# A change to a kernel

A Trainium2 kernel in raw Bass. Each change is traced through the code before it is run; then its result is given, and at the end why.

## The inputs

From the reference program:

~~~python
D_MODEL = 1024
BATCH = 1
SEQ = 1024
DEPTH = 1
N_META = 16
HEAD_DIM = 64
CONV_WIDTH = D_MODEL // 4
CONV_HEADS = CONV_WIDTH // HEAD_DIM
CONV_K = 3
POOL_WIDTH = D_MODEL // 4
POOL_WINDOWS = (2, 4, 8, 16)
N_POOL_GROUPS = len(POOL_WINDOWS)
PG = POOL_WIDTH // N_POOL_GROUPS
ATTN_WIDTH = D_MODEL // 2
ATTN_HEADS = ATTN_WIDTH // HEAD_DIM
MIX_WIDTH = CONV_WIDTH + POOL_WIDTH + ATTN_WIDTH
IN_WIDTH = 3 * CONV_WIDTH + POOL_WIDTH + 3 * ATTN_WIDTH
D_FF = 4 * D_MODEL
Q_BLOCK = 128
EPS = 1e-6
SPLITS = (CONV_WIDTH, 2 * CONV_WIDTH, 3 * CONV_WIDTH,
          3 * CONV_WIDTH + POOL_WIDTH,
          3 * CONV_WIDTH + POOL_WIDTH + ATTN_WIDTH,
          3 * CONV_WIDTH + POOL_WIDTH + 2 * ATTN_WIDTH)
kernel_name = "hybrid_conv_pool_stickbreak_trunk"
_drawn_inputs = setup_inputs
def setup_inputs(seed: int = 0) -> dict:
    key = jax.random.key(seed)
    ks = jax.random.split(key, 12)
    f32 = jnp.float32
    nrm = lambda k, s: jax.random.normal(k, s, f32)
    return {
        "x": nrm(ks[0], (BATCH, SEQ, D_MODEL)),
        "meta_tokens": nrm(ks[1], (N_META, D_MODEL)),
        "g_mix": 1.0 + 0.02 * nrm(ks[2], (DEPTH, D_MODEL)),
        "w_in": nrm(ks[3], (DEPTH, D_MODEL, IN_WIDTH)) * D_MODEL ** -0.5,
        "w_conv": nrm(ks[4], (DEPTH, CONV_K, CONV_WIDTH)) * CONV_K ** -0.5,
        "w_pool": nrm(ks[5], (DEPTH, N_POOL_GROUPS, PG, PG)) * PG ** -0.5,
        "pool_scale": 1.0 + 0.02 * nrm(ks[6], (DEPTH, POOL_WIDTH)),
        "w_out": nrm(ks[7], (DEPTH, MIX_WIDTH, D_MODEL)) * MIX_WIDTH ** -0.5,
        "g_mlp": 1.0 + 0.02 * nrm(ks[8], (DEPTH, D_MODEL)),
        "w_up": nrm(ks[9], (DEPTH, D_MODEL, D_FF)) * D_MODEL ** -0.5,
        "w_down": nrm(ks[10], (DEPTH, D_FF, D_MODEL)) * D_FF ** -0.5,
        "g_final": 1.0 + 0.02 * nrm(ks[11], (D_MODEL,)),
    }
def setup_inputs(seed=0):
    import zlib
    import numpy as np
    out = dict(_drawn_inputs(seed))
    spreads = {}
    factors = {'meta_tokens': 2.744,
     'g_mix': 2.988,
     'pool_scale': 31.506,
     'g_mlp': 13.403,
     'g_final': 7.973}
    for name, (base, spread) in spreads.items():
        noise = np.random.default_rng([zlib.crc32(name.encode()), seed]).standard_normal(out[name].shape)
        drawn = base * np.exp(spread * noise) if base else spread * noise
        out[name] = __import__('jax').numpy.asarray(drawn.astype(out[name].dtype))
    for name, factor in factors.items():
        out[name] = (out[name] * factor).astype(out[name].dtype)
    return out
~~~

## The kernel

This version passes the check below. Parts that the changes do not touch are left out, as marked.

~~~python
from contextlib import ExitStack
import concourse.bass as bass
from concourse import mybir
F32 = mybir.dt.float32
F32R = mybir.dt.float32r
BF16 = mybir.dt.bfloat16
ALU = mybir.AluOpType
ACT = mybir.ActivationFunctionType
P = 128
BANK = 512
EPS = 1e-6
MASKED = -float(2 ** 40)
CLAMP = -20.0
def trunk(nc, x, meta_tokens, g_mix, w_in, w_conv, w_pool, pool_scale, w_out, g_mlp, w_up, w_down, g_final, out):
    SEQ, D = x.shape[1], x.shape[2]
    N_META = meta_tokens.shape[0]
    L = N_META + SEQ
    CONV = w_conv.shape[2]
    PG = w_pool.shape[2]
    POOL = w_pool.shape[1] * PG
    MIX = w_out.shape[1]
    ATTN = MIX - CONV - POOL
    HD = 64
    D_FF = w_up.shape[2]
    KT = D // P
    KH = KT // 2
    NT = SEQ // P
    LP = 1044
    CH = LP // 3
    HEADS = ATTN // HD
    PAIRS = HEADS // 2
    FT = D_FF // P
    FC = FT // 2
    Q0, K0, V0 = 3 * CONV + POOL, 3 * CONV + POOL + ATTN, 3 * CONV + POOL + 2 * ATTN
    WINDOWS = (2, 4, 8, 16)
    assert w_in.shape[0] == 1 and x.shape[0] == 1 and D == 1024 and SEQ == 1024 and L <= LP and N_META == 16
    x_tok = x.rearrange("b (t p) d -> p (b t) d", p=P)
    out_tok = out.rearrange("b (t p) d -> p (b t) d", p=P)
# ... lines 39 to 42 left out
    KB = 1024
    base = -(-nc.sbuf_base // 64) * 64
    FEAT = base
# ... lines 46 to 52 left out
    CONST = R4B + (NT + 1) * ATTN * 4
    ROW = -(-4 * LP // 32) * 32
    def at(name, shape, dt, offset):
        return nc.alloc_sbuf_tensor_at(name, shape, dt, offset=offset)
# ... lines 57 to 109 left out
    scale_w = at("scale_w", [P, 2], F32, c + 2112)
    stats = at("stats", [P, 5, 32], F32, c + 2144)
    assert c + 2784 <= nc.sbuf_usable_end
    with ExitStack() as ctx:
        psum = ctx.enter_context(nc.psum_tensor("psum", [P, 8, BANK], F32))
        def sem(name):
            return ctx.enter_context(nc.semaphore(name))
        consts_made, small_loaded, pool_w_zeroed = sem("consts_made"), sem("small_loaded"), sem("pool_w_zeroed")
        x_loaded = [sem("x_loaded0"), sem("x_loaded1")]
        ss_ready, ms_ready, sd_ready, xn_ready = sem("ss_ready"), sem("ms_ready"), sem("sd_ready"), sem("xn_ready")
        x_turned, xt_hi_ready, xt_lo_ready = sem("x_turned"), sem("xt_hi_ready"), sem("xt_lo_ready")
        dve_step, pool_step = sem("dve_step"), sem("pool_step")
        win_loaded = [sem("win_loaded0"), sem("win_loaded1")]
        wv_loaded = [sem(f"wv_loaded{i}") for i in range(4)]
        wv_hi_ready, wv_lo_pool, wv_lo_dve = sem("wv_hi_ready"), sem("wv_lo_pool"), sem("wv_lo_dve")
        win_hi_ready, win_lo_ready = sem("win_hi_ready"), sem("win_lo_ready")
        v_ready, v_saved = sem("v_ready"), sem("v_saved")
        proj_ready, proj_free = sem("proj_ready"), [sem("proj_free0"), sem("proj_free1")]
        pooled_ready, pool_ready, mixed_ready = sem("pooled_ready"), sem("pool_ready"), sem("mixed_ready")
        k_hi_ready, q_hi_ready, qk_lo_ready, v_op_ready = (
            sem("k_hi_ready"), sem("q_hi_ready"), sem("qk_lo_ready"), sem("v_op_ready"))
        z_ready, z_saved, clamped, exp_ready, ln_ready, w_ready, f_ready, fbuf_free = (
            sem("z_ready"), sem("z_saved"), sem("clamped"), sem("exp_ready"), sem("ln_ready"), sem("w_ready"),
            sem("f_ready"), sem("fbuf_free"))
        turned, a_ready, ring_used, edge_used = sem("turned"), sem("a_ready"), sem("ring_used"), sem("edge_used")
        y_hi_ready, y_lo_ready = sem("y_hi_ready"), sem("y_lo_ready")
        raw_loaded = [sem(f"raw_loaded{i}") for i in range(4)]
        g_mix_loaded, h_loaded, g_mlp_loaded, g_final_loaded = sem("g_mix_loaded"), sem("h_loaded"), sem("g_mlp_loaded"), sem("g_final_loaded")
        w_hi_ready, w_lo_ready = sem("w_hi_ready"), sem("w_lo_ready")
        part_ready, h_added = sem("part_ready"), sem("h_added")
        ss2_ready, ms2_ready, sd2_ready, hn_ready, h_turned, ht_hi_ready, ht_lo_ready = (
            sem("ss2_ready"), sem("ms2_ready"), sem("sd2_ready"), sem("hn_ready"), sem("h_turned"),
            sem("ht_hi_ready"), sem("ht_lo_ready"))
        up_ready, relu_ready, square_ready, m_hi_ready, m_lo_ready = (
            sem("up_ready"), sem("relu_ready"), sem("square_ready"), sem("m_hi_ready"), sem("m_lo_ready"))
        down_ready, down_added = sem("down_ready"), sem("down_added")
        ss3_ready, ms3_ready, sd3_ready, o_made, stored = (
            sem("ss3_ready"), sem("ms3_ready"), sem("sd3_ready"), sem("o_made"), [sem("stored0"), sem("stored1")])
        Z_RING, F_RING, FBUF_RING, T_RING, W_RING, E_RING, Y_RING = 2, 4, 2, 4, 5, 2, 2
        M_RING, ADD_RING = 2, 4
        GROUPS = 2 * NT
        DOWN_RING = 2 * GROUPS
        late = [("pool", 3 * CONV), ("pool", 3 * CONV + P)]
        for j in range(CONV // P):
            late += [("cc", CONV + j * P), ("cx", 2 * CONV + j * P), ("cb", j * P)]
        FIRST_LATE = 2 * PAIRS
        WIN_RAW = 2
        WV = KT // 4
        N_TILES = FIRST_LATE + len(late)
        JOBS = NT // 2
        BODY = 2 * JOBS
        def chunks(q):
            n = N_META + P * (q + 1) + 2
            parts = -(-n // BANK)
            w = -(-n // parts)
            w += w % 2
            return [(i * w, min(w, n - i * w)) for i in range(parts)]
        def part_of(n):
            return n % JOBS
        def z_index(n, s):
            return sum(len(chunks(2 * part_of(i) + t)) for i in range(n + 1) for t in range(2 if i < n else s))
        Z_BODY = z_index(2 * JOBS, 0)
        def tiles(n):
            return part_of(n) + 2
        def tile_index(n):
            return sum(tiles(i) for i in range(n))
        def ring_index(n):
            return sum(tiles(i) - 1 for i in range(n))
        def keys(n, s):
            return N_META + P * (2 * part_of(n) + s + 1)
        T_BODY, RING_BODY = tile_index(BODY), ring_index(BODY)
        assert Z_BODY % 2 == 0 and T_BODY % 4 == 0 and RING_BODY % W_RING == 0
        def job_after(p, n, k):
            return (p, n + k) if n + k < BODY else (p + 1, n + k - BODY)
        def key_tiles(n, g):
            return [b for b in (2 * g - 2, 2 * g - 1) if b <= 2 * part_of(n)]
        RING_HEAD = RING_BODY // 2
        TURN0 = KT + 2 + 4
        def place(j, down, up):
            return 2 * j + down if up else j
        def slot(j, down, up):
            return (TURN0 + place(j, down, up)) % 4
        def rank(c, j, down, up):
            return c * 4 + (TURN0 + place(j, down, up))
        def loads(c, j, down, up):
            return c * 16 + 16 * ((TURN0 + place(j, down, up)) // 4 + 1)
        block = ctx.enter_context(nc.Block())
        @block.sync
        def _(sp):
            def load_x(t):
                if t >= 2:
                    sp.wait_ge(xn_ready, t - 1)
                if t == 0:
                    sp.dma_start(x_buf[0:N_META, 0, :], meta_tokens).then_inc(x_loaded[0], 16)
                else:
                    sp.dma_start(x_buf[:, t % 2, :], x_tok[:, t - 1, :]).then_inc(x_loaded[t % 2], 16)
            def load_win(n, col, free):
                sp.wait_ge(win_lo_ready, free)
                sp.dma_start(win_raw[:, n % 2], win_v[:, :, bass.ds(col, P)]).then_inc(win_loaded[n % 2], 16)
# ... lines 209 to 216 left out
            for j in range(CONV // P):
                sp.dma_start(conv_w[:, j, :], w_conv[0, :, j * P:(j + 1) * P].rearrange("t p -> p t"),
                             allow_slow_non_contiguous=True).then_inc(small_loaded, 16)
            sp.dma_start(scale_w[:], pool_scale.rearrange("a (j p) -> p (a j)", p=P),
                         allow_slow_non_contiguous=True).then_inc(small_loaded, 16)
            sp.wait_ge(pool_w_zeroed, 1)
            for g in range(len(WINDOWS)):
# ... lines 224 to 236 left out
            def load_raw(slot, src, free):
                if free is not None:
                    sp.wait_ge(w_lo_ready, free)
                dst = raw[:, slot, :]
                if len(src.shape) == 3:
                    dst = dst.rearrange("p (k n) -> p k n", k=KT)
                sp.dma_start(dst, src).then_inc(raw_loaded[slot], 16)
            for k in range(KT):
                load_raw(k % 4, wout_v[:, k, :], k - 3 if k >= 4 else None)
                if k == 3:
                    sp.wait_ge(y_lo_ready, PAIRS * BODY + Y_RING)
                    sp.dma_start(g_mlp_b[:], g_mlp[0].partition_broadcast(P)).then_inc(g_mlp_loaded, 16)
            for f in range(2):
                load_raw((KT + f) % 4, wup_v[:, :, f * P:(f + 1) * P], KT + f - 3)
            def turn(c, up):
                for j in range(2):
                    if up:
                        load_raw(slot(j, 0, up), wup_v[:, :, bass.ds(c * (2 * P) + (4 + j) * P, P)], rank(c, j, 0, up) - 3)
                    load_raw(slot(j, 1, up), wdown_v[:, bass.ds(c * 2 + (2 + j), 1), :].rearrange("p a n -> p (a n)"),
                             rank(c, j, 1, up) - 3)
            turn(-1, True)
            with sp.Fori(0, (FC - 2) // 2) as i:
                turn(i * 2, True)
                turn(i * 2 + 1, True)
            turn(FC - 2, False)
            sp.wait_ge(up_ready, FT)
# ... lines 263 to 269 left out
        def _(pool):
            nc.gpsimd.sem_inc(win_lo_ready, WIN_RAW)
            nc.gpsimd.memset(pool_w[:], 0.0).then_inc(pool_w_zeroed, 1)
            nc.gpsimd.memset(ident[:], 0.0).then_inc(consts_made, 1)
            nc.gpsimd.memset(ident_bf[:], 0.0).then_inc(consts_made, 1)
            nc.gpsimd.memset(mask_bf[:], 0.0).then_inc(consts_made, 1)
            pool.wait_ge(consts_made, 3)
            for eye in (ident, ident_bf):
                nc.gpsimd.affine_select(out=eye[:], in_=eye[:], compare_op=ALU.not_equal, fill=1.0, base=0,
                                        pattern=[[-1, P]], channel_multiplier=1).then_inc(consts_made, 1)
            nc.gpsimd.affine_select(out=mask_bf[:], in_=mask_bf[:], compare_op=ALU.is_gt, fill=MASKED, base=0,
                                    pattern=[[-1, P + 2]], channel_multiplier=1).then_inc(consts_made, 1)
            for half in (xt_hi, xt_lo):
                nc.gpsimd.memset(half[:, :, L:LP].bitcast(F32), 0.0).then_inc(consts_made, 1)
            nc.gpsimd.memset(v_all[:, 0, :], 0.0).then_inc(consts_made, 1)
            CONSTS = 9
            def split_win(n, slot):
                pool.wait_ge(win_hi_ready, n + 1)
                nc.gpsimd.tensor_tensor(win_lo[:, slot], win_raw[:, slot % 2], win_hi[:, slot].bitcast(F32),
                                        ALU.subtract).then_inc(win_lo_ready, 1)
            for i in (0, 2):
                pool.wait_ge(wv_hi_ready, i + 1)
                ks = slice(i * WV, (i + 1) * WV)
                nc.gpsimd.tensor_tensor(wv_lo[:, ks, :], wv_raw[:, ks, :], wv_hi[:, ks, :].bitcast(F32),
                                        ALU.subtract).then_inc(wv_lo_pool, 1)
            with pool.Fori(0, PAIRS // 2) as i:
                for j in range(4):
                    split_win(i * 4 + j, j)
            for n in range(FIRST_LATE, N_TILES):
                split_win(n, n % 4)
            pool.wait_ge(mixed_ready, 4)
            for head in range(HEADS):
                if head >= 2:
                    pool.wait_ge(ring_used, (head - 1) * RING_HEAD + W_RING)
                nc.gpsimd.tensor_copy(v_op[:, head % 2], v_all[:, :, head * HD:(head + 1) * HD]).then_inc(v_op_ready, 1)
            def split_raw(i, hi, lo, s):
                pool.wait_ge(w_hi_ready, i + 1)
                nc.gpsimd.tensor_tensor(lo, raw[:, s, :], hi.bitcast(F32), ALU.subtract).then_inc(w_lo_ready, 1)
            def flat(t, j):
                return t[:, j].rearrange("p k n -> p (k n)")
            for k in range(KT):
                split_raw(k, wo_hi[k // KH][:, k % KH, :], wo_lo[k // KH][:, k % KH, :], k % 4)
            for f in range(2):
                split_raw(KT + f, flat(up_hi, f), flat(up_lo, f), (KT + f) % 4)
            def turn(c, odd, up):
                for j in range(2):
                    pool.wait_ge(relu_ready, c * 2 + (3 + j + M_RING))
                    nc.gpsimd.tensor_tensor(m_f32[:, j, :], m_f32[:, j, :], m_f32[:, j, :],
                                            ALU.mult).then_inc(square_ready, 1)
                    if up:
                        split_raw(rank(c, j, 0, up), flat(up_hi, j), flat(up_lo, j), slot(j, 0, up))
                    d = 2 * (1 - odd) + j
                    split_raw(rank(c, j, 1, up), down_hi[:, d, :], down_lo[:, d, :], slot(j, 1, up))
            turn(-1, 1, True)
            with pool.Fori(0, (FC - 2) // 2) as i:
                turn(i * 2, 0, True)
                turn(i * 2 + 1, 1, True)
            turn(FC - 2, 0, False)
        @block.scalar
        def _(act):
            nc.scalar.sem_inc(z_saved, Z_RING)
            nc.scalar.sem_inc(a_ready, T_RING)
            nc.scalar.sem_inc(relu_ready, M_RING)
            def split_win(slot, loaded):
                act.wait_ge(win_loaded[slot % 2], loaded)
                nc.scalar.activation(win_hi[:, slot], win_raw[:, slot % 2], ACT.Copy).then_inc(win_hi_ready, 1)
            def square_sum(t):
                r = N_META if t == 0 else P
                act.wait_ge(x_loaded[t % 2], 16 * (t // 2 + 1))
                if t >= 1:
                    act.wait_ge(ss_ready, t)
                nc.scalar.activation(x_junk[0:r, :], x_buf[0:r, t % 2, :], ACT.Square,
                                     accum_out=stats[0:r, 0, t:t + 1]).then_inc(ss_ready, 1)
                act.wait_ge(ms_ready, t + 1)
                nc.scalar.activation(stats[0:r, 2, t:t + 1], stats[0:r, 1, t:t + 1], ACT.Sqrt).then_inc(sd_ready, 1)
            def turned_x(t):
                r, c0 = (N_META, 0) if t == 0 else (P, N_META + (t - 1) * P)
                b = 2 * (t % 2)
                return slice(c0, c0 + r), psum[:, b:b + 2, :].rearrange("p b (k n) -> p (b k) n", k=KH)[:, :, 0:r]
            def save_v(t):
                r = N_META if t == 0 else P
                act.wait_ge(v_ready, t + 1)
                nc.scalar.activation(v_all[0:r, t, :], psum[0:r, 6 + t % 2, :], ACT.Copy).then_inc(v_saved, 1)
            def split_wv(i):
                act.wait_ge(wv_loaded[i], 16)
                ks = slice(i * WV, (i + 1) * WV)
                nc.scalar.activation(wv_hi[:, ks, :], wv_raw[:, ks, :], ACT.Copy).then_inc(wv_hi_ready, 1)
            for t in range(NT + 2):
                if t <= NT:
                    square_sum(t)
                if t >= 1:
                    cols, ps = turned_x(t - 1)
                    act.wait_ge(x_turned, t)
                    nc.scalar.activation(xt_hi[:, :, cols], ps, ACT.Copy).then_inc(xt_hi_ready, 1)
                for i in ((), (0,), (1, 2), (3,))[t] if t < 4 else ():
                    split_wv(i)
                if t in (6, 7):
# ... lines 367 to 373 left out
            def save_proj(kind, i, s):
                if kind == "k":
                    nc.scalar.activation(k_all[:, i, :].rearrange("p (c n) -> p c n", c=3), psum[:, 3 * s:3 * s + 3, 0:CH],
                                         ACT.Copy).then_inc(proj_free[s], 1)
                else:
                    nc.scalar.activation(q_all[:, i, :], psum[:, 3 * s:3 * s + 2, :].rearrange("p b n -> p (b n)"),
                                         ACT.Copy, scale=HD ** -0.5).then_inc(proj_free[s], 1)
# ... lines 381 to 403 left out
            def k_prep(p, a):
                r = HD * a
                nc.scalar.activation(k_op[0:HD, a, :], k_all[r:r + HD, p, :], ACT.Copy).then_inc(k_hi_ready, 1)
            def save_z(p, n, s):
                i = z_index(n, s)
                act.wait_ge(f_ready, p * 2 * BODY + (2 * n + s + 1))
                for j, (c0, w) in enumerate(chunks(2 * part_of(n) + s)):
                    act.wait_ge(z_ready, p * Z_BODY + (i + j + 1))
                    nc.scalar.activation(zbuf[2 * (n % 2) + s][:, c0:c0 + w], psum[:, (i + j) % Z_RING, 0:w],
                                         ACT.Copy).then_inc(z_saved, 1)
            def softplus_z(p, n, s):
                N, f = keys(n, s), fbuf[2 * (n % 2) + s]
                i = p * 2 * BODY + (2 * n + s + 1)
                act.wait_ge(clamped, i)
                nc.scalar.activation(f[:, 0:N], f[:, 0:N], ACT.Exp, scale=-1.0).then_inc(exp_ready, 1)
                act.wait_ge(exp_ready, i)
                nc.scalar.activation(f[:, 0:N], f[:, 0:N], ACT.Ln, bias=1.0).then_inc(ln_ready, 1)
            def exp_a(p, n, g):
                i = tile_index(n) + g
                act.wait_ge(turned, p * T_BODY + (i + 1))
                if g == 0:
                    act.wait_ge(edge_used, p * BODY + (n + 1))
                    dst = a_edge[:, n % E_RING, :]
                else:
                    k = ring_index(n) + g - 1
                    act.wait_ge(ring_used, p * RING_BODY + (k + 1))
                    dst = a_ring[:, k % W_RING, 0:2 * P * len(key_tiles(n, g))]
                lo = P if g == 0 else 0
                nc.scalar.activation(dst, psum[:, 2 + i % T_RING, lo:lo + dst.shape[1]], ACT.Exp,
                                     scale=-1.0).then_inc(a_ready, 1)
            def slot_of(p, n, last):
                one, two = job_after(p, n, 0), job_after(p, n, 2)
                follows = n + 2 < BODY or not last
                for g in range(tiles(n)):
                    exp_a(*one, g)
                    if follows and g < 2:
                        save_z(*two, g)
                if follows:
                    softplus_z(*two, 0)
                    softplus_z(*two, 1)
                if n % JOBS == 2 and not last:
                    k_prep(p + 1, n // JOBS)
            nc.scalar.preload_act_table_set("natural_log_exp_and_others")
            act.wait_ge(mixed_ready, 4)
            k_prep(0, 0)
            for n in range(2):
                for s in range(2):
                    save_z(0, n, s)
                for s in range(2):
                    softplus_z(0, n, s)
            k_prep(0, 1)
            slot_of(0, 0, False)
            with act.Fori(0, PAIRS - 1) as p:
                for n in range(1, BODY + 1):
                    slot_of(p, n, False)
            for n in range(1, BODY):
                slot_of(PAIRS - 1, n, True)
            def split_raw(hi, s, loaded):
                act.wait_ge(raw_loaded[s], loaded)
                nc.scalar.activation(hi, raw[:, s, :], ACT.Copy).then_inc(w_hi_ready, 1)
            def flat(t, j):
                return t[:, j].rearrange("p k n -> p (k n)")
            act.wait_ge(y_lo_ready, PAIRS * BODY + Y_RING)
            for k in range(KT):
                split_raw(wo_hi[k // KH][:, k % KH, :], k % 4, 16 * (k // 4 + 1))
# ... lines 469 to 487 left out
            def turn(c, odd, up):
                for j in range(2):
                    act.wait_ge(up_ready, c * 2 + (3 + j))
                    act.wait_ge(m_lo_ready, c * 2 + (3 + j))
                    nc.scalar.activation(m_f32[:, j, :], psum[:, 2 * j:2 * j + 2, :].rearrange("p b n -> p (b n)"),
                                         ACT.Relu).then_inc(relu_ready, 1)
                    if up:
                        split_raw(flat(up_hi, j), slot(j, 0, up), loads(c, j, 0, up))
                    act.wait_ge(down_ready, c * GROUPS + DOWN_RING)
                    split_raw(down_hi[:, 2 * (1 - odd) + j, :], slot(j, 1, up), loads(c, j, 1, up))
            act.wait_ge(part_ready, GROUPS)
            turn(-1, 1, True)
            with act.Fori(0, (FC - 2) // 2) as i:
                turn(i * 2, 0, True)
                turn(i * 2 + 1, 1, True)
            turn(FC - 2, 0, False)
            for t in range(NT):
                act.wait_ge(down_added, (FC - 1) * GROUPS + 2 * t + 2 + ADD_RING)
# ... lines 506 to 512 left out
        def _(dve):
            nc.vector.sem_inc(proj_free[0], 1)
            nc.vector.sem_inc(proj_free[1], 1)
            nc.vector.sem_inc(f_ready, F_RING)
            nc.vector.sem_inc(y_lo_ready, Y_RING)
            nc.vector.sem_inc(m_lo_ready, M_RING)
            nc.vector.sem_inc(down_added, ADD_RING)
            steps = [0]
            def link(ins):
                steps[0] += 1
                ins.then_inc(dve_step, 1)
                dve.wait_ge(dve_step, steps[0])
            def norm(t):
                r = N_META if t == 0 else P
                dve.wait_ge(ss_ready, t + 1)
                nc.vector.tensor_scalar(stats[0:r, 1, t:t + 1], stats[0:r, 0, t:t + 1], 1.0 / D, EPS, ALU.mult,
                                        ALU.add).then_inc(ms_ready, 1)
                dve.wait_ge(sd_ready, t + 1)
                link(nc.vector.reciprocal(stats[0:r, 4, t:t + 1], stats[0:r, 2, t:t + 1]))
                if t >= 2:
                    dve.wait_ge(x_turned, t - 1)
                nc.vector.scalar_tensor_tensor(xn_buf[0:r, t % 2, :], x_buf[0:r, t % 2, :], stats[0:r, 4, t:t + 1],
                                               g_mix_b[0:r, :], ALU.mult, ALU.mult).then_inc(xn_ready, 1)
            def turned_x(t):
                r, c0 = (N_META, 0) if t == 0 else (P, N_META + (t - 1) * P)
                b = 2 * (t % 2)
                return slice(c0, c0 + r), psum[:, b:b + 2, :].rearrange("p b (k n) -> p (b k) n", k=KH)[:, :, 0:r]
# ... lines 540 to 575 left out
            for j in range(2):
# ... lines 577 to 582 left out
                for tap in range(3):
                    src = row_b[:, N_META - 2 + tap:N_META - 2 + tap + SEQ]
                    if tap == 0:
                        link(nc.vector.tensor_scalar(row_c[:, 0:SEQ], src, conv_w[:, j, 0:1], None, ALU.mult))
                    else:
                        link(nc.vector.scalar_tensor_tensor(row_c[:, 0:SEQ], src, conv_w[:, j, tap:tap + 1], row_c[:, 0:SEQ],
                                                            ALU.mult, ALU.add))
                n += 1
                dve.wait_ge(proj_ready, n + 1)
                nc.vector.tensor_tensor(row_d[:], psum[:, 3 * (n % 2):3 * (n % 2) + 2, :].rearrange("p b n -> p (b n)"),
                                        row_c[:, 0:SEQ], ALU.mult).then_inc(proj_free[n % 2], 1)
                dve.wait_ge(proj_free[n % 2], (n) // 2 + 2)
                link(nc.vector.tensor_copy(feat_hi[0][:, j, :], row_d[:]))
                nc.vector.tensor_tensor(feat_lo[0][:, j, :], row_d[:], feat_hi[0][:, j, :].bitcast(F32),
                                        ALU.subtract).then_inc(mixed_ready, 1)
            def qk_prep(p, a):
                r = HD * a
                dve.wait_ge(k_hi_ready, p * 2 + (a + 1))
                nc.vector.tensor_tensor(k_op[HD:P, a, :], k_all[r:r + HD, p, :], k_op[0:HD, a, :].bitcast(F32),
                                        ALU.subtract).then_inc(qk_lo_ready, 1)
                for o in (0, HD):
                    nc.vector.tensor_copy(q_hi[o:o + HD, a, :], q_all[r:r + HD, p, :]).then_inc(q_hi_ready, 1)
                dve.wait_ge(q_hi_ready, p * 4 + (2 * a + 1))
                nc.vector.tensor_tensor(q_lo[0:HD, a, :], q_all[r:r + HD, p, :], q_hi[0:HD, a, :].bitcast(F32),
                                        ALU.subtract).then_inc(qk_lo_ready, 1)
            def clamp(p, n, s):
                N, b = keys(n, s), 2 * (n % 2) + s
                dve.wait_ge(z_saved, p * Z_BODY + (z_index(n, s) + len(chunks(2 * part_of(n) + s)) + Z_RING))
                dve.wait_ge(fbuf_free, p * BODY + (n + 1))
                nc.vector.tensor_scalar(fbuf[b][:, 0:N], zbuf[b][:, 0:N], CLAMP, None,
                                        ALU.max).then_inc(clamped, 1)
            def log_sigmoid(p, n, s):
                N, b = keys(n, s), 2 * (n % 2) + s
                z, f = zbuf[b], fbuf[b]
                i = p * 2 * BODY + (2 * n + s + 1)
                dve.wait_ge(ln_ready, i)
                nc.vector.scalar_tensor_tensor(f[:, 0:N], f[:, 0:N], -1.0, z[:, 0:N], ALU.mult, ALU.min).then_inc(w_ready, 1)
            def scan(p, n, s):
                N, b = keys(n, s), 2 * (n % 2) + s
                z, f = zbuf[b], fbuf[b]
                i = p * 2 * BODY + (2 * n + s + 1)
                dve.wait_ge(w_ready, i)
                nc.vector.tensor_tensor_scan(f[:, 0:N][:, ::-1], z[:, 1:N + 1][:, ::-1], f[:, 0:N][:, ::-1], -MASKED,
                                             ALU.add, ALU.subtract).then_inc(f_ready, 1)
            def features(p, n):
                m, r = part_of(n), HD * (n // JOBS)
                y, cols = psum[0:HD, 6 + n % 2, 0:2 * P], slice(m * 2 * P, (m + 1) * 2 * P)
                hi = feat_hi[1][r:r + HD, p, cols]
                dve.wait_ge(ring_used, p * RING_BODY + (ring_index(n + 1) + W_RING))
                nc.vector.tensor_copy(hi, y).then_inc(y_hi_ready, 1)
                dve.wait_ge(y_hi_ready, p * BODY + (n + 1))
                nc.vector.tensor_tensor(feat_lo[1][r:r + HD, p, cols], y, hi.bitcast(F32), ALU.subtract).then_inc(y_lo_ready, 1)
            def slot_of(p, n, last):
                zero, one, two = job_after(p, n, 0), job_after(p, n, 1), job_after(p, n, 2)
                for s in range(2):
                    if n + 1 < BODY or not last:
                        log_sigmoid(*one, s)
                    if n + 2 < BODY or not last:
                        clamp(*two, s)
                    if n + 1 < BODY or not last:
                        scan(*one, s)
                if n > 0:
                    features(p, n - 1)
                if n % JOBS == 3 and not last:
                    qk_prep(p + 1, n // JOBS)
            qk_prep(0, 0)
            for n in range(2):
                for s in range(2):
                    clamp(0, n, s)
            for s in range(2):
                log_sigmoid(0, 0, s)
                scan(0, 0, s)
            qk_prep(0, 1)
            slot_of(0, 0, False)
            with dve.Fori(0, PAIRS - 1) as p:
                for n in range(1, BODY + 1):
                    slot_of(p, n, False)
            for n in range(1, BODY):
                slot_of(PAIRS - 1, n, True)
            features(PAIRS - 1, BODY - 1)
            def add_part(t):
                for j in range(2):
                    i = 2 * t + j
                    dve.wait_ge(part_ready, i + 1)
                    nc.vector.tensor_tensor(h[:, t, j * BANK:(j + 1) * BANK], psum[:, i % 8 if t < NT // 2 else i % 4, :],
                                            h[:, t, j * BANK:(j + 1) * BANK], ALU.add).then_inc(h_added, 1)
            dve.wait_ge(h_loaded, 16)
            dve.wait_ge(g_mlp_loaded, 16)
            for t in range(NT // 2):
                add_part(t)
            def norm_h(t):
                dve.wait_ge(ss2_ready, t + 1)
                nc.vector.tensor_scalar(stats[:, 1, 16 + t:17 + t], stats[:, 0, 16 + t:17 + t], 1.0 / D, EPS, ALU.mult,
                                        ALU.add).then_inc(ms2_ready, 1)
                dve.wait_ge(sd2_ready, t + 1)
                link(nc.vector.reciprocal(stats[:, 4, 16 + t:17 + t], stats[:, 2, 16 + t:17 + t]))
                if t >= 1:
                    dve.wait_ge(h_turned, t)
                nc.vector.scalar_tensor_tensor(hn[:], h[:, t, :], stats[:, 4, 16 + t:17 + t], g_mlp_b[:], ALU.mult,
                                               ALU.mult).then_inc(hn_ready, 1)
# ... lines 683 to 695 left out
            def add_down(c, g):
                t, j = g // 2, g % 2
                dve.wait_ge(down_ready, c * GROUPS + (g + 1 + DOWN_RING))
                nc.vector.tensor_tensor(h[:, t, j * BANK:(j + 1) * BANK], psum[:, 4 + g % ADD_RING, :],
                                        h[:, t, j * BANK:(j + 1) * BANK], ALU.add).then_inc(down_added, 1)
            def turn(c, odd, down):
                for j in range(2):
                    s = 2 * (1 - odd) + j
                    dve.wait_ge(down_ready, c * GROUPS + DOWN_RING)
                    dve.wait_ge(square_ready, c * 2 + (3 + j))
                    nc.vector.tensor_copy(m_hi[:, s, :], m_f32[:, j, :]).then_inc(m_hi_ready, 1)
                    dve.wait_ge(m_hi_ready, c * 2 + (3 + j))
                    nc.vector.tensor_tensor(m_lo[:, s, :], m_f32[:, j, :], m_hi[:, s, :].bitcast(F32),
                                            ALU.subtract).then_inc(m_lo_ready, 1)
                    if down:
                        for g in range(NT * j, NT * (j + 1)):
                            add_down(c, g)
            turn(-1, 1, False)
            with dve.Fori(0, (FC - 2) // 2) as i:
                turn(i * 2, 0, True)
                turn(i * 2 + 1, 1, True)
            turn(FC - 2, 0, True)
            def final(t):
                dve.wait_ge(ss3_ready, t + 1)
                nc.vector.tensor_scalar(stats[:, 3, 8 + t:9 + t], stats[:, 3, t:t + 1], 1.0 / D, EPS, ALU.mult,
                                        ALU.add).then_inc(ms3_ready, 1)
                dve.wait_ge(sd3_ready, t + 1)
                link(nc.vector.reciprocal(stats[:, 3, 24 + t:25 + t], stats[:, 3, 16 + t:17 + t]))
                if t >= 2:
                    dve.wait_ge(stored[t % 2], 16 * (t // 2))
                nc.vector.scalar_tensor_tensor(o_buf[:, t % 2, :], h[:, t, :], stats[:, 3, 24 + t:25 + t], g_final_b[:],
                                               ALU.mult, ALU.mult).then_inc(o_made, 1)
            dve.wait_ge(g_final_loaded, 16)
            for g in range(GROUPS):
                add_down(FC - 1, g)
                if g >= 3 and g % 2:
                    final(g // 2 - 1)
            final(NT - 1)
        @block.tensor
        def _(pe):
            nc.tensor.sem_inc(fbuf_free, FBUF_RING)
            nc.tensor.sem_inc(ring_used, W_RING)
            nc.tensor.sem_inc(edge_used, E_RING)
            nc.tensor.sem_inc(down_ready, DOWN_RING)
            def turn_x(t):
                r = N_META if t == 0 else P
                pe.wait_ge(xn_ready, t + 1)
                if t >= 2:
                    pe.wait_ge(xt_lo_ready, t - 1)
                for k in range(KT):
                    b, c0 = 2 * (t % 2) + k // KH, (k % KH) * P
                    ins = nc.tensor.transpose(psum[:, b, c0:c0 + r], xn_buf[0:r, t % 2, k * P:(k + 1) * P], ident[0:r, 0:r])
                ins.then_inc(x_turned, 1)
            def project_v(t):
                r, c0 = (N_META, 0) if t == 0 else (P, N_META + (t - 1) * P)
                pe.wait_ge(xt_lo_ready, t + 1)
                if t >= 2:
                    pe.wait_ge(v_saved, t - 1)
                for k in range(KT):
                    if t == 0 and k % (2 * WV) == 0:
                        pe.wait_ge(wv_lo_pool, k // (2 * WV) + 1)
                    if t == 0 and k % (2 * WV) == WV:
                        pe.wait_ge(wv_lo_dve, k // (2 * WV) + 1)
                    for i, (a, w) in enumerate(((xt_hi, wv_hi), (xt_hi, wv_lo), (xt_lo, wv_hi))):
                        ins = nc.tensor.matmul(psum[0:r, 6 + t % 2, :], a[:, k, c0:c0 + r], w[:, k, :], start=(k == 0 and i == 0),
                                               stop=(k == KT - 1 and i == 2))
                ins.then_inc(v_ready, 1)
            pe.wait_ge(consts_made, 9)
# ... lines 764 to 768 left out
            def project(n, kind, ready, free):
# ... lines 770 to 772 left out
                if kind in ("q", "cb"):
                    cuts = [(N_META + c * BANK, BANK) for c in range(2)]
                else:
                    cuts = [(c * CH, CH) for c in range(3)]
                for k in range(KT):
                    for i, (w, a) in enumerate(((win_hi, xt_hi), (win_hi, xt_lo), (win_lo, xt_hi))):
                        for b, (c0, cw) in enumerate(cuts):
                            ins = nc.tensor.matmul(psum[:, 3 * s + b, 0:cw], w[:, slot4, k, :], a[:, k, c0:c0 + cw],
                                                   start=(k == 0 and i == 0), stop=(k == KT - 1 and i == 2))
                ins.then_inc(proj_ready, 1)
            with pe.Fori(0, PAIRS // 2) as i:
                for j in range(4):
                    project(j, "kq"[j % 2], i * 4 + (j + 1 + WIN_RAW), i * 2 + (j // 2 + 1))
            def map_pool(j):
                pe.wait_ge(pooled_ready, j + 1)
                if j == 0:
                    pe.wait_ge(v_saved, NT + 1)
                else:
                    pe.wait_ge(mixed_ready, j)
                for c in range(2):
                    ins = nc.tensor.matmul(psum[:, 6 + c, :], pool_w[:, j, :], row_d[:, c * BANK:(c + 1) * BANK], start=True,
                                           stop=True)
                ins.then_inc(pool_ready, 1)
            for n, (kind, _) in enumerate(late, FIRST_LATE):
# ... lines 797 to 799 left out
            def logits(p, n, s, j):
                a = n // JOBS
                i, q = z_index(n, s), 2 * part_of(n) + s
                if n % JOBS == 0 and s == 0 and j == 0:
                    pe.wait_ge(qk_lo_ready, p * 4 + (2 * a + 2))
                    pe.wait_ge(q_hi_ready, p * 4 + (2 * a + 2))
                c0, w = chunks(q)[j]
                b = (i + j) % Z_RING
                pe.wait_ge(z_saved, p * Z_BODY + (i + j + 1))
                last = j == len(chunks(q)) - 1
                if last:
                    nc.tensor.matmul(psum[:, b, w - P - 2:w], ident_bf[:], mask_bf[:], start=True, stop=False,
                                     skip_group_check=True)
                nc.tensor.matmul(psum[:, b, 0:w], q_hi[:, a, q * P:(q + 1) * P], k_op[:, a, c0:c0 + w], start=not last,
                                 stop=False, skip_group_check=True)
                nc.tensor.matmul(psum[:, b, 0:w], q_lo[0:HD, a, q * P:(q + 1) * P], k_op[0:HD, a, c0:c0 + w], start=False,
                                 stop=True, skip_group_check=True).then_inc(z_ready, 1)
            def turn_f(p, n, g):
                m = part_of(n)
                i = tile_index(n) + g
                pe.wait_ge(a_ready, p * T_BODY + (i + 1))
                f = fbuf[2 * (n % 2):2 * (n % 2) + 2]
                if g == 0:
                    parts = [(1, 1, N_META + P * (2 * m + 1)), (2, 0, 0), (3, 1, 0)]
                else:
                    parts = [(2 * j + s, s, N_META + P * b) for j, b in enumerate(key_tiles(n, g)) for s in range(2)]
                for dst, s, c0 in parts:
                    ins = nc.tensor.transpose(psum[:, 2 + i % T_RING, dst * P:(dst + 1) * P], f[s][:, c0:c0 + P], ident[:])
                ins.then_inc(turned, 1)
            def weigh(p, n, g):
                m, a = part_of(n), n // JOBS
                i = tile_index(n) + g
                pe.wait_ge(a_ready, p * T_BODY + (i + 1 + T_RING))
                if g == 0:
                    if m == 0:
                        pe.wait_ge(v_op_ready, p * 2 + (a + 1))
                    pe.wait_ge(y_lo_ready, p * BODY + (n + 1))
                    e = n % E_RING
                    halves = [(0, a_edge[:, e, P:3 * P]), (2 * m + 2, a_edge[:, e, 0:P])]
                else:
                    s = (ring_index(n) + g - 1) % W_RING
                    halves = [(b + 1, a_ring[:, s, 2 * P * j:2 * P * (j + 1)]) for j, b in enumerate(key_tiles(n, g))]
                for j, (b, w) in enumerate(halves):
                    lo = 2 * P - w.shape[1]
                    ins = nc.tensor.matmul(psum[0:HD, 6 + n % 2, lo:2 * P], v_op[:, a, b, :], w, start=(g == 0 and j == 0),
                                           stop=(g == tiles(n) - 1 and j == len(halves) - 1))
                ins.then_inc(ring_used if g else edge_used, 1)
            def slot_of(p, n, last):
                zero, two = job_after(p, n, 0), job_after(p, n, 2)
                m = part_of(n)
                pe.wait_ge(f_ready, p * 2 * BODY + (2 * n + 2 + F_RING))
                for g in range(min(tiles(n), T_RING)):
                    turn_f(*zero, g)
                if tiles(n) <= T_RING:
                    nc.tensor.sem_inc(fbuf_free, 1)
                g = 0
                if n + 2 < BODY or not last:
                    for s in range(2):
                        for j in range(len(chunks(2 * part_of(two[1]) + s))):
                            logits(*two, s, j)
                            if n > 0 and g < tiles(n - 1):
                                weigh(p, n - 1, g)
                                g += 1
                        if s == 0 and tiles(n) > T_RING:
                            turn_f(*zero, T_RING)
                            nc.tensor.sem_inc(fbuf_free, 1)
                elif tiles(n) > T_RING:
                    turn_f(*zero, T_RING)
                    nc.tensor.sem_inc(fbuf_free, 1)
                if n > 0:
                    for g in range(g, tiles(n - 1)):
                        weigh(p, n - 1, g)
            for n in range(2):
                for s in range(2):
                    for j in range(len(chunks(2 * part_of(n) + s))):
                        logits(0, n, s, j)
            slot_of(0, 0, False)
            with pe.Fori(0, PAIRS - 1) as p:
                for n in range(1, BODY + 1):
                    slot_of(p, n, False)
            for n in range(1, BODY):
                slot_of(PAIRS - 1, n, True)
            for g in range(tiles(BODY - 1)):
                weigh(PAIRS - 1, BODY - 1, g)
            def part(t, k, bank):
                for j in range(2):
                    y = (feat_hi[k // KH], feat_lo[k // KH])
                    w = (wo_hi[k // KH], wo_lo[k // KH])
                    for i, (u, v) in enumerate(((0, 0), (0, 1), (1, 0))):
                        ins = nc.tensor.matmul(psum[:, bank + j, :], y[u][:, k % KH, t * P:(t + 1) * P],
                                               w[v][:, k % KH, j * BANK:(j + 1) * BANK], start=(k == 0 and i == 0),
                                               stop=(k == KT - 1 and i == 2))
                    if k == KT - 1:
                        ins.then_inc(part_ready, 1)
            pe.wait_ge(z_saved, PAIRS * Z_BODY + Z_RING)
            pe.wait_ge(a_ready, PAIRS * T_BODY + T_RING)
            pe.wait_ge(y_lo_ready, PAIRS * BODY + Y_RING)
            for k in range(KT):
                pe.wait_ge(w_lo_ready, k + 1)
                if k >= KH:
                    pe.wait_ge(y_lo_ready, (k - KH + 1) * BODY + Y_RING)
                for t in range(NT // 2):
                    part(t, k, 2 * t)
            def turn_h(t):
                pe.wait_ge(hn_ready, t + 1)
                if t >= 2:
                    pe.wait_ge(ht_lo_ready, 2 * (t - 1))
                for k in range(KT):
                    ins = nc.tensor.transpose(psum[:, 4 + 2 * (t % 2) + k // KH, (k % KH) * P:(k % KH + 1) * P],
                                              hn[:, k * P:(k + 1) * P], ident[:])
                ins.then_inc(h_turned, 1)
# ... lines 911 to 917 left out
            def up(f, j, ready, c):
                b = 2 * j + c
                for k in range(KT):
                    hh, hl = feat_hi[k // KH], feat_lo[k // KH]
                    for i, (w, a) in enumerate(((up_hi, hh), (up_hi, hl), (up_lo, hh))):
                        ins = nc.tensor.matmul(psum[:, b, :], w[:, j, k, :], a[:, k % KH, c * BANK:(c + 1) * BANK],
                                               start=(k == 0 and i == 0), stop=(k == KT - 1 and i == 2))
                return ins
            def down(c, odd, g):
                t, j = g // 2, g % 2
                pe.wait_ge(down_added, c * GROUPS + (g + 1))
                for d in range(2):
                    s = 2 * odd + d
                    for i, (m, w) in enumerate(((m_hi, down_hi), (m_hi, down_lo), (m_lo, down_hi))):
                        ins = nc.tensor.matmul(psum[:, 4 + g % ADD_RING, :], m[:, s, t * P:(t + 1) * P],
                                               w[:, s, j * BANK:(j + 1) * BANK], start=(d == 0 and i == 0),
                                               stop=(d == 1 and i == 2))
                ins.then_inc(down_ready, 1)
            for t in range(NT // 2, NT - 1):
# ... lines 937 to 943 left out
            for f in range(2):
                up(f, f, None, 1).then_inc(up_ready, 1)
            def turn(c, odd, has_up, last):
                for j in range(2):
                    if has_up:
                        pe.wait_ge(w_lo_ready, rank(c - 1, j, 0, True) + 1)
                        pe.wait_ge(relu_ready, c * 2 + (3 + j))
                        up(None, j, None, 0)
                        up(None, j, None, 1).then_inc(up_ready, 1)
                    if j == 0:
                        pe.wait_ge(w_lo_ready, rank(c - 1, 1, 1, not last) + 1)
                        pe.wait_ge(m_lo_ready, c * 2 + (2 + M_RING))
                    for g in range(NT * j, NT * (j + 1)):
                        down(c, odd, g)
            with pe.Fori(0, (FC - 2) // 2) as i:
                turn(i * 2, 0, True, False)
                turn(i * 2 + 1, 1, True, False)
            turn(FC - 2, 0, True, False)
            turn(FC - 1, 1, False, True)
_INS = ["x", "meta_tokens", "g_mix", "w_in", "w_conv", "w_pool", "pool_scale", "w_out", "g_mlp", "w_up", "w_down", "g_final"]
def kernel(**inputs):
# ... lines 965 to 967 left out
    from concourse.bass_utils import run_bass_kernel_spmd as _run
    nc = _bacc.Bacc("TRN2", target_bir_lowering=False, num_devices=1)
    arrays, args = {}, []
    for name in _INS:
        a = _np.ascontiguousarray(inputs[name])
        arrays[f"in_{name}_dram"] = a
        args.append(nc.dram_tensor(f"in_{name}_dram", a.shape, _mybir.dt.from_np(a.dtype), kind="ExternalInput").ap())
    shape = inputs["x"].shape
    args.append(nc.dram_tensor("out_0_dram", shape, _mybir.dt.float32, kind="ExternalOutput").ap())
# ... lines 977 to 980 left out
~~~

## The check

Each version is built for the chip and then run in the instruction-level simulator with its race detector on. The run must end, and the outputs must be finite and agree with the reference within bounds. A version can fail by a data race, a semaphore race, a deadlock, NaN or inf, wrong values, a read of memory that it has not written, or a refusal by the build. The simulator fills memory that was never written with NaN and refuses most reads of bytes that still belong to an earlier tile.

## Change 1, to the kernel above

~~~diff
--- before.py
+++ after.py
@@ -435,9 +435,9 @@
                 one, two = job_after(p, n, 0), job_after(p, n, 2)
                 follows = n + 2 < BODY or not last
                 for g in range(tiles(n)):
-                    exp_a(*one, g)
                     if follows and g < 2:
                         save_z(*two, g)
+                    exp_a(*one, g)
                 if follows:
                     softplus_z(*two, 0)
                     softplus_z(*two, 1)
@@ -846,26 +846,19 @@
                 ins.then_inc(ring_used if g else edge_used, 1)
             def slot_of(p, n, last):
                 zero, two = job_after(p, n, 0), job_after(p, n, 2)
-                m = part_of(n)
-                pe.wait_ge(f_ready, p * 2 * BODY + (2 * n + 2 + F_RING))
-                for g in range(min(tiles(n), T_RING)):
-                    turn_f(*zero, g)
-                if tiles(n) <= T_RING:
-                    nc.tensor.sem_inc(fbuf_free, 1)
                 g = 0
-                if n + 2 < BODY or not last:
-                    for s in range(2):
+                for s in range(2):
+                    if n + 2 < BODY or not last:
                         for j in range(len(chunks(2 * part_of(two[1]) + s))):
                             logits(*two, s, j)
                             if n > 0 and g < tiles(n - 1):
                                 weigh(p, n - 1, g)
                                 g += 1
-                        if s == 0 and tiles(n) > T_RING:
-                            turn_f(*zero, T_RING)
-                            nc.tensor.sem_inc(fbuf_free, 1)
-                elif tiles(n) > T_RING:
-                    turn_f(*zero, T_RING)
-                    nc.tensor.sem_inc(fbuf_free, 1)
+                    if s == 0:
+                        pe.wait_ge(f_ready, p * 2 * BODY + (2 * n + 2 + F_RING))
+                        for i in range(tiles(n)):
+                            turn_f(*zero, i)
+                        nc.tensor.sem_inc(fbuf_free, 1)
                 if n > 0:
                     for g in range(g, tiles(n - 1)):
                         weigh(p, n - 1, g)
~~~

### Trace

1. The hunks, in order.
   - ACT `slot_of`: `save_z(*two, g)` for g = 0, 1 moves ahead of `exp_a(*one, g)`. It touches zbuf, PSUM banks 0-1 (z), banks 2-5 (turned tiles), a_edge, a_ring, and semaphores z_ready, z_saved, a_ready, f_ready, turned, edge_used, ring_used.
   - PE `slot_of`, top: the unused `m`, the early `f_ready` wait, the first up-to-four `turn_f` calls and the early `fbuf_free` increment go away.
   - PE `slot_of`, s loop: it always runs twice, with logits under the old condition. After s = 0 it waits on `f_ready`, runs every `turn_f` of job n, then `sem_inc(fbuf_free, 1)`. The two five-tile branches vanish.

2. Constants: NT = 8, JOBS = 4, BODY = 8, and tiles are 2, 3, 4, 5 for parts 0 to 3. In slot n, ACT runs exp_a(n) and save_z(n+2). PE runs logits(n+2), turn_f(n) and weigh(n-1). DVE runs log_sigmoid/scan(n+1) and clamp(n+2). The new PE loop uses `i` inside `turn_f(*zero, i)`, while `g` keeps the weigh cursor. The cursor is not overwritten, so weighs are neither skipped nor repeated.

3. Do first-half logits deadlock now that they precede the turns? `pe.wait_ge(z_saved, p * Z_BODY + (i + j + 1))` begins with a credit of 2, so chunk i needs chunk i-2 saved. For slot 0, job 2 s=0 has n = 16+640-128+2 = keys through q=4, that is 16+128*5+2 = 658, so two chunks. The preceding chunks are saved in ACT's prologue. For job 3, q=6, there are 914 columns and two chunks; q=7 has 1042 columns, so three. The third chunk of q=7 needs the first saved. ACT reaches `save_z(*two, 1)` after exp_a(n,0), whose turn PE has already issued. With save_z(two,0) now first in ACT's slot, no first-half save waits on a turn of this slot.

4. That save also waits `f_ready` at 2(n+2)+1 with credit 4, so it needs 2n+1 scans: job n's s=0 scan. DVE performs it in slot n-1. That wait also orders the zbuf overwrite after scan(n,0) has read the same zbuf. log_sigmoid(n,0), another reader, signals w_ready before that scan. Closed for both halves.

5. Five-tile trip, n = 3, tile_index = 9. turn_f(3,4) is tile 13 and waits a_ready 14; with credit 4 that means ten exps, which includes exp_a(3,0), tile 9. ACT order is save_z(5,0), exp_a(3,0), save_z(5,1), exp_a(3,1). PE has issued logits(5,0) and turn_f(3,0), so tile 9 gets its `turned` 10. Its edge_used wait is 4 with credit 2: two edge weighs, jobs 0 and 1, which are finished by slot 2. So turn 4 goes through before logits(5,1). save_z(5,1) then waits only on logits that follow. No cycle.

6. Remaining exps: exp_a(3,4) is ring entry k = ring_index(3)+3 = 6+3 = 9. It waits ring_used 10 with credit 5, so five ring weighs: entries 0-4, within jobs 0-2. Job 2's weighs run on PE in slot 3 and need only exps of job 2, finished in ACT slot 2. weigh's y_lo wait n+1 with credit 2 needs features(n-2) relative to its own job, which DVE issued earlier. Closed.

7. DVE side: scan(n,1) must precede the turns. DVE slot n-1 holds clamp(n+1,1) before it, which needs save_z(n+1,1) and `fbuf_free` n+2 with credit 2, that is n increments: the turns of jobs 0 to n-1. PE made all of those by slot n-1. features(n-2), next in that DVE slot, needs weigh(n-2), also issued in PE slot n-1. No cycle.

8. Wrap and tail. At n = 8 inside the Fori, zero is (p+1, 0), with two tiles, and f_ready is p*16+22, which with credit 4 is eighteen scans: sixteen of pair p and two of p+1. In the last pair, n = 6 and 7 issue no logits. At s = 0 they wait and turn, and at n = 7 the fifth turn needs exp_a(7,0), which ACT runs first as `follows` is false. One fbuf_free increment remains per job, so the counts keep agreeing.

9. PSUM: z uses banks 0-1, turns use 2 + i%4, and weighs use 6-7. A turn into bank 2 + i%4 still waits on the exp of tile i-4. A logits write still waits on the save of its bank. The move changes no bank, and no pair of engines meets in one bank unordered.

10. fbuf reuse: clamp(n+2,0) writes `fbuf[b][:, 0:N]`, the buffer turn_f(n) reads. Formerly, for up to four tiles, logits(n+2,0) followed the turns on PE. The z_saved wait therefore also proved the transposes complete, since the Trainium skill's TensorE page says matmuls complete in program order. Now logits(n+2,0) precede the turns, so that proof is gone. For s = 1 it remains, because logits(n+2,1) follow the turns.

11. What orders s = 0 now is `dve.wait_ge(fbuf_free, p * BODY + (n + 1))` against the bare `nc.tensor.sem_inc(fbuf_free, 1)`. Take n = 0: turn_f(0,·) reads f[0] at columns 0-127 and 16-143, and clamp(2,0) writes 0:656. They overlap. The count is right: clamp of job 2 needs 3, which is credit 2 plus job 0's increment.

12. Does that increment prove completion? The Trainium skill's PSUM page warns that a sequencer increment after a matmul can fire before the matmul finishes, and that only an engine-attached update or a drain proves it. Whether `sem_inc` lowers to a plain sequencer op or to one that waits for the engine is not stated. Did the earlier version lean on it? Its fifth turn at part 3 came after logits(n+2,0), and of the signals that clamp(n+2,0) waits on, only this increment followed it. That turn reads b = 6, columns 784-911, while clamp of part 1 writes 0:400. The columns are disjoint, so the earlier version gives no proof.

13. On the other side, no other purpose for fbuf_free is visible than guarding these reads, and the wait names the right job. If the increment retires in order behind the transposes, every fbuf access is ordered. The later Exp and Ln on f follow `clamped`, so they inherit that order.

14. k_op and q_hi reuse: k_prep at n % 4 == 2 and qk_prep at n % 4 == 3 still follow the z_ready and z_saved waits for the last logits of that head, issued at slot 4a+1. Unchanged by the move.

15. Forecast: no cycle, miscount or bank conflict is found. The riskiest new access is clamp(n+2,0) over the fbuf that turn_f(n) reads. The line that closes it is `nc.tensor.sem_inc(fbuf_free, 1)` together with the clamp's wait, provided the increment trails the transposes' completion. If it does not, the first failure is a data race on fbuf. The matched moves on ACT and PE, and a guard with exactly the right count, tip the forecast to a pass, with that race as the main doubt.

Verdict before the run: it passes the check (chance of passing: 62 in 100).

### Result

The version failed with a data race.

~~~text
RaceCondition: Single-core race (core 0)
WRITE(fbuf0_76) without proper synchronization with prior op READ(fbuf0_76) which is PE instruction #1321, but this WRITE is only synchronized with PE instructions through #1319.
Prior Instruction I-3916 :  PE Matmult out=[dt.float32@psum_set+1280:[[4096, 128], [1, 128]]] in=[dt.float32@ident_104_set:[[128, 128], [1, 128]], dt.float32@fbuf0_76_set:[[1040, 128], [1, 128]]] start_tensor_calc=True stop_tensor_calc=True is_transpose=True tile_size=(128, 128) tile_position=(0, 0) 
Current Instruction I-1789 : DVE TensorScalarPtr wait:S[fbuf_free]>=3 out=[dt.float32@fbuf0_76_set:[[1040, 128], [1, 656]]] in=[dt.float32@zbuf0_72_set:[[1044, 128], [1, 656]], -20] op0=AluOpType.max reverse0=False op1=AluOpType.bypass reverse1=False apply_transpose=False is_tensor_scalar_addr=False is_scalar_tensor_tensor=False is_tensor_tensor_scan=False negate_second_output=False  update:S[clamped]++1
~~~

## Trying a fix

Step 12 found it: the bare `nc.tensor.sem_inc(fbuf_free, 1)` does not prove that transpose #1321 read `fbuf0_76` before I-1789, despite `S[fbuf_free]>=3`. PE must observe job n's last `turned` increment first; waiting there also covers the fifth turn and keeps the new order.

~~~diff
--- before.py
+++ after.py
@@ -859,4 +859,5 @@
                         for i in range(tiles(n)):
                             turn_f(*zero, i)
+                        pe.wait_ge(turned, p * T_BODY + tile_index(n + 1))
                         nc.tensor.sem_inc(fbuf_free, 1)
                 if n > 0:
~~~

The last transpose of job n brings `turned` to `p * T_BODY + tile_index(n + 1)`; at n = 8 that adds the next pair's two tiles. The wait needs only transposes already issued, so it adds no cycle, and all increments of `turned` come from PE in order. The doubt is whether the race detector passes the observed completion on through the bare `sem_inc`, or whether a second fault hides behind this one. Chance of passing: 88 in 100.

The patched version passed the check.

The run confirms that the wait on `turned` before `nc.tensor.sem_inc(fbuf_free, 1)` closes the race, and the check found no second fault behind it; the patched version was not run on a chip. The patch cures the fault and keeps both moves of the change. It gives up some overlap: PE also holds the work that it issues next, `logits(n+2, 1)` and the remaining `weigh` calls of that slot, until job n's transposes are complete, although the race needs only the clamp to follow them.

## Why change 1 failed

The rule is from the Trainium skill's PSUM page: sem ops are sequencer instructions, which wait only for earlier work to be dispatched, so an increment by itself signals completion only when it is attached to the engine instruction or put on a drain. Formerly `logits(n+2, 0)` followed the first four turns, so the clamp's `z_saved` wait proved those transposes done; the s = 1 clamp keeps that cover. By the page's rule a chip may overwrite f before the transpose reads it (not run).

The trace in hindsight. Steps 10 and 11 found the exact pair, and step 12 named the rule, but step 12 went wrong at "Whether `sem_inc` lowers to a plain sequencer op or to one that waits for the engine is not stated". The PSUM page lists sem ops among sequencer-only instructions. Step 13 then took purpose and a right count for proof of completion, with "no other purpose for fbuf_free is visible than guarding these reads", and step 15 forecast a pass on it.

The code showed the contrast: the other PE progress signals printed there ride on an instruction, as in `ins.then_inc(turned, 1)`, while the bare `sem_inc` otherwise hands out starting credits. Step 12's disjoint columns (784-911 against 0:400) hold, and explain why the old fifth turn was safe. The patched version keeps the bare increment but makes PE wait for the attached one first.

Step 3 has a slip: "16+640-128+2" is 530, not the span of 658 that the same sentence then gives correctly. It does not alter the finding.

To carry over. When a change moves an engine's work past the instructions whose completion another engine waits on, check what the remaining signal proves. It proves completion when it is attached to that work, put on a drain, or issued after a wait on such a signal. By the PSUM page a bare `sem_inc` alone does not prove that an earlier read or write has finished.
